# A change to a kernel

A Trainium2 kernel in raw Bass. Each change is traced through the code before it is run; then its result is given, and at the end why.

## The inputs

From the reference program:

~~~python
D_MODEL = 1024
BATCH = 1
SEQ = 512
DEPTH = 2
GRID_W = 64
CTX_LEN = 256
N_EVEN = (DEPTH + 1) // 2
N_ODD = DEPTH // 2
EPS = 1e-6
ML_HEADS = 4
ML_DK = 64
ML_DV = 128
ML_CHUNK = 64
SC_WIDTH = D_MODEL // 2
CONV_K = 3
HYB_SIZES = (ML_HEADS * ML_DK, ML_HEADS * ML_DK, ML_HEADS * ML_DV, ML_HEADS * ML_DV, 4 * ML_HEADS, SC_WIDTH, SC_WIDTH, SC_WIDTH)
HYB_IN = sum(HYB_SIZES)
HYB_OUT = ML_HEADS * ML_DV + SC_WIDTH
ATT_HEADS = 16
KV_HEADS = 4
HEAD_DIM = 64
ATT_IN = (ATT_HEADS + 2 * KV_HEADS) * HEAD_DIM
Q_BLOCK = 128
ROPE_THETA = 10000.0
MLP_HIDDEN = 4 * D_MODEL
MEM_LEN = 256
ROPE_THETA_2 = 500000.0
MLA_HEADS = 8
MLA_NOPE = 64
MLA_ROPE = 32
MLA_V = 64
MLA_Q_LORA = 384
MLA_KV_LORA = 256
DIFF_HEADS = 8
DIFF_D = 64
DIFF_ROT = DIFF_D // 4
MEM_HEADS = 4
MEM_HD = 128
N_BRANCH = 3
D_FF = 4 * D_MODEL
DEEPNORM_ALPHA = (2 * DEPTH) ** 0.25
DEEPNORM_BETA = (8 * DEPTH) ** -0.25
LN_EPS = 1e-5
MLA_OUT = MLA_HEADS * MLA_V
DIFF_QK = DIFF_HEADS * 2 * DIFF_D
def setup_inputs(seed=0):
    out = dict(first_inputs(seed))
    for name, value in second_inputs(seed + 1).items():
        if name != "x":
            out[name + "_2"] = value
    return out
def setup_inputs(seed=0):
    import zlib
    import numpy as np
    out = dict(_drawn_inputs(seed))
    spreads = {}
    factors = {'mlstm_norm_g': 5.931,
     'q_norm_g': 8.0,
     'k_norm_g': 8.0,
     'b_gate_2': 8.0,
     'mla_q_norm_2': 8.0,
     'mla_kv_norm_2': 8.0,
     'mla_w_uq_2': 3.527,
     'diff_lambda_2': 5.394,
     'diff_subln_2': 8.0}
    for name, (base, spread) in spreads.items():
        noise = np.random.default_rng([zlib.crc32(name.encode()), seed]).standard_normal(out[name].shape)
        drawn = base * np.exp(spread * noise) if base else spread * noise
        out[name] = __import__('jax').numpy.asarray(drawn.astype(out[name].dtype))
    for name, factor in factors.items():
        out[name] = (out[name] * factor).astype(out[name].dtype)
    return out
~~~

## The kernel

This version passes the check below. Parts that the changes do not touch are left out, as marked.

~~~python
from contextlib import ExitStack, contextmanager
import concourse.bass as bass
from concourse import mybir
F32, F32R, I32 = mybir.dt.float32, mybir.dt.float32r, mybir.dt.int32
ACT, ALU, AXX, AXXY = mybir.ActivationFunctionType, mybir.AluOpType, mybir.AxisListType.X, mybir.AxisListType.XY
P = 128
D, KT = 1024, 8
CTX, SEQ = 256, 512
TOK = CTX + SEQ
HALF = TOK // 2
X0 = CTX
EPS, LN_EPS = 1e-6, 1e-5
# ... lines 13 to 26 left out
    def next(self, n=1):
        self.k += n
        return self.base + self.k
# ... lines 30 to 34 left out
        self.scored, self.exps_done, self.maxima_ready, self.combined = Count(), Count(), Count(), Count()
        self.high_done, self.low_ready, self.raw_done, self.turned_ready = Count(), Count(), Count(), Count()
        self.operands_ready, self.values_ready = Count(), Count()
# ... lines 38 to 47 left out
    def __init__(self, done, entered, free=None):
        self.done, self.entered, self.free = done, entered, free
        self.at, self.count, self.uses = 0, Count(), [Count() for _ in range(4)]
# ... lines 51 to 67 left out
def repeat(eng, trips, tiles, n_tiles, counts=(), chain=None):
# ... lines 69 to 77 left out
    tiles.at = 0
    eng.sem_inc(tiles.entered, 1)
    with eng.Fori(0, trips) as i:
# ... lines 81 to 83 left out
        if chain:
            eng.wait_ge(chain[0], chain[1].base + chain[1].k)
            assert chain[1].k < chain[2], chain[1].k
            eng.sem_inc(chain[0], chain[2] - chain[1].k)
# ... lines 88 to 90 left out
    tiles.at = 0
    for (c, s), (b, k) in zip(pairs, starts):
        c.base, c.k = b, k + trips * s
def build(nc, a, out, n_blocks, extra):
    with ExitStack() as ctx:
# ... lines 96 to 99 left out
        psum = ctx.enter_context(nc.psum_tensor("psum", [P, 8, 512], F32))
        X = sb("X", [P, KT, TOK])
        Hh, Hl = sb("Hh", [P, KT, TOK], F32R), sb("Hl", [P, KT, TOK], F32R)
        Gh, Gl = sb("Gh", [P, KT, TOK], F32R), sb("Gl", [P, KT, TOK], F32R)
        raw = sb("raw", [P, 2, WORDS])
        Wh, Wl = sb("Wh", [P, 2, WORDS], F32R), sb("Wl", [P, 2, WORDS], F32R)
        M = sb("M", [P, 4096])
        hand = sb("hand", [P, 2, 512])
        Ph, Pl = sb("Ph", [P, 2, 512], F32R), sb("Pl", [P, 2, 512], F32R)
        Qh, Ql = sb("Qh", [P, 512], F32R), sb("Ql", [P, 512], F32R)
        Kh, Kl = sb("Kh", [P, TOK], F32R), sb("Kl", [P, TOK], F32R)
        Vh, Vl = sb("Vh", [P, 6, P], F32R), sb("Vl", [P, 6, P], F32R)
        diag = sb("diag", [P, 4, P])
        S0, S1 = sb("S0", [P, 512]), sb("S1", [P, 512])
# ... lines 114 to 134 left out
        bank_free = [sem(f"bank_free{b}") for b in range(4)]
# ... lines 136 to 138 left out
        for_pe, for_act = sem("for_pe"), sem("for_act")
# ... lines 140 to 146 left out
        scored, exps_done, maxima_ready, combined = sem("scored"), sem("exps_done"), sem("maxima_ready"), sem("combined")
        high_done, low_ready, raw_done, turned_ready = sem("high_done"), sem("low_ready"), sem("raw_done"), sem("turned_ready")
        operands_ready, values_ready = sem("operands_ready"), sem("values_ready")
# ... lines 150 to 193 left out
        def _(pool):
            pool.sem_inc(w_low, 2)
            with pool.Fori(0, n_blocks // 2) as i:
                for s in range(2):
                    pool.wait_ge(w_high, 2 * i + s + 1)
                    for q in range(4):
                        c = slice(q * WORDS // 4, (q + 1) * WORDS // 4)
                        last = pool.tensor_tensor(Wl[:, s, c], raw[:, s, c], Wh[:, s, c].bitcast(F32), ALU.subtract)
# ... lines 202 to 209 left out
    at = 0
# ... lines 211 to 217 left out
        lo, hi = max(t0, p0), min(t0 + n, p0 + pn)
# ... lines 219 to 227 left out
def latent_scratch(v):
    M = v["M"]
# ... lines 230 to 236 left out
def norm_scratch(v, at):
    M = v["M"]
# ... lines 239 to 251 left out
def act_program(nc, block, v, n_blocks, extra):
    X, M, hand, raw, Wh, psum, vec, lvec, sc, tab = (v[n] for n in ("X", "M", "hand", "raw", "Wh", "psum", "vec", "lvec", "sc", "tab"))
    S0, S1, D32 = v["S0"], v["S1"], v["D32"]
    handed, hand_free, a_chain, for_act = v["handed"], v["hand_free"], v["a_chain"], v["for_act"]
    @block.scalar
    def _(act):
# ... lines 258 to 309 left out
        def shifted_layer_norm(bcol, residual):
# ... lines 311 to 314 left out
            for k in range(KT):
                act.wait_ge(for_act, wants.next())
                bias = v["lvec"][:, bcol + k:bcol + k + 1]
                act.activation(v["Hh"][:, k, X0:TOK], scaled[k % 4], ACT.Identity, bias=bias).then_inc(handed, 1)
# ... lines 319 to 323 left out
        def shifted_rms(segs, layer, which, at=1024):
# ... lines 325 to 358 left out
        act.sem_inc(hand_free, 2)
# ... lines 360 to 377 left out
        for h in range(ML_HEADS):
            point = used_beside_ada(2, point)
            point = used_beside_ada(2, point)
            for group, n in ((0, CTX), (1, SEQ)):
                tiles.skip(2)
                for kt, dirs in ML_KEYS[group]:
                    act.wait_ge(for_act, wants.next())
                    for d in dirs:
                        lo, hi, dg = ml_range(group, kt, d)
                        S, j = (S0, 0) if d == "f" else (S1, 1)
                        bias = dict(bias=v["acol"][:, j, kt, h:h + 1])
# ... lines 389 to 419 left out
        diff_counts = DiffCounts()
# ... lines 421 to 436 left out
        act.sem_inc(v["exps_done"], 2)
# ... lines 438 to 443 left out
def second_act(act, v, tiles, used, used_centred, give, from_bank, loop, l, mlp, shifted_layer_norm, wants,
               next_weights, diff_counts):
    lvec, sc, psum = v["lvec"], v["sc"], v["psum"]
    def gate_from(b, i, m):
        at = LVEC["b_gate"] + i * KT + m
        from_bank(b, SEQ, ACT.Sigmoid, bias=lvec[:, at:at + 1])
    def gate(i, m):
# ... lines 451 to 475 left out
    from_bank(tiles.look(act), 4, ACT.Sqrt, scale=1.0 / 256, bias=sc[:, 60:61])
# ... lines 477 to 487 left out
    memory_act(act, v, tiles, next_weights, gate, diff_counts)
# ... lines 489 to 495 left out
def attention_views(v):
    flat = v["stage"].rearrange("p s c -> p (s c)")
    exps = [flat[:, 1536 * s:1536 * (s + 1)] for s in range(2)]
    k32, k2 = v["tab"][:, 0:TOK], v["tab"][:, TOK:2 * TOK]
    M = v["M"]
    q_raw, q_sq = ([M[:, (t + j) * SEQ:(t + j + 1) * SEQ] for j in range(2)] for t in (2, 4))
    v_raw = M[:, 6 * SEQ:6 * SEQ + TOK]
    soft = v["ada_sum"][:, 0, :]
    root_q = [[soft[:, 20 + 16 * p + 8 * t:28 + 16 * p + 8 * t] for t in range(2)] for p in range(2)]
    return exps, k32, k2, q_raw, q_sq, v_raw, soft[:, 12:14], soft[:, 14:16], soft[:, 16:18], soft[:, 52:66], root_q
def key_rows(wide, narrow, i, qt):
    q = slice(qt % 2 * P, (qt % 2 + 1) * P)
    return wide[:, 4 * i:4 * i + 4, q] if i < 2 else narrow[:].rearrange("p k (a q) -> p (k a) q", a=2)[:, :, q]
def attention_act(act, v, tiles, next_weights, counts):
    psum, vec = v["psum"], v["vec"]
# ... lines 511 to 519 stand in the diff
    def high_weights(u):
        for i in range(3):
            b = tiles.look(act)
            act.activation(key_rows(Gh, Ph, i, u % 4), psum[:, b, :].rearrange("p (k q) -> p k q", q=P),
                           ACT.Copy).then_inc(v["high_done"], 1)
    def high_output(g, t, half):
        b = tiles.look(act)
        mine, q = slice(64 * (g % 2), 64 * (g % 2) + 64), slice(X0 + 256 * half, X0 + 256 * half + 256)
        for a in range(2):
            act.activation(Gh[64 * a:64 * a + 64, 2 * g + t, q], psum[mine, b, 256 * a:256 * a + 256],
                           ACT.Copy).then_inc(v["high_done"], 1)
    def keys():
        for j in range(2):
            b = tiles.look(act)
            c = slice(j * HALF, (j + 1) * HALF)
            act.activation(k32[:, c], psum[:, b, 0:HALF], ACT.Copy)
            act.activation(k2[:, c], psum[:, b, 0:HALF], ACT.Square).then_inc(v["raw_done"], 1)
        next_weights()
    def queries(t):
        b = tiles.look(act)
        act.activation(q_raw[t], psum[:, b, :], ACT.Copy, scale=vec[:, VEC["qg"]:VEC["qg"] + 1])
# ... lines 541 to 547 left out
    def root(n):
        b = tiles.look(act)
        act.activation(roots[:, 0:n], psum[:, b, 0:n], ACT.Sqrt, scale=1.0 / 64, bias=v["sc"][:, 60:61]).then_inc(v["roots_done"], 1)
    def high_keys():
        act.activation(Kh[:], k32, ACT.Copy).then_inc(v["high_done"], 1)
    def high_queries(t):
        act.activation(Qh[:], q_raw[t], ACT.Copy).then_inc(v["high_done"], 1)
# ... lines 555 to 610 left out
def latent_act(act, v, tiles, from_bank, next_weights, gate_from, gate, counts):
    psum, X, stage, soft, S0 = (v[n] for n in ("psum", "X", "stage", "soft", "S0"))
    root_q = latent_scratch(v)[4]
    Hh, Gh, Kh, Qh, Vh = (v[n] for n in ("Hh", "Gh", "Kh", "Qh", "Vh"))
    def exps(n):
        s, j = n % 3, n % 2
        act.wait_ge(v["maxima_ready"], counts.maxima_ready.next())
# ... lines 618 to 624 left out
    def keys_and_raw_values(head):
        b = tiles.look(act)
        r = 4 + 2 * (head % 2)
        act.activation(Kh[0:64, 0:SEQ], psum[0:64, b, :], ACT.Copy).then_inc(v["high_done"], 1)
        act.activation(X[:, r:r + 2, 0:CTX], psum[:, b, :].rearrange("p (a t) -> p a t", t=CTX), ACT.Copy).then_inc(v["raw_done"], 1)
    def high_queries():
        act.wait_ge(v["turned_ready"], counts.turned_ready.next())
        act.activation(Qh[0:96, :], S0[0:96, :], ACT.Copy).then_inc(v["high_done"], 1)
# ... lines 633 to 639 left out
    def high_output(head):
        b = tiles.look(act)
        rows = slice(64 * (head % 2), 64 * (head % 2) + 64)
        act.activation(Gh[rows, head // 2, X0:TOK], psum[64:128, b, :], ACT.Copy).then_inc(v["high_done"], 1)
# ... lines 644 to 654 left out
    from_bank(tiles.look(act), 4, ACT.Sqrt, scale=1.0 / 384, bias=v["sc"][:, 60:61])
# ... lines 656 to 661 left out
        more, before = h < 7, h > 0
# ... lines 663 to 676 left out
        for qt in range(4):
# ... lines 678 to 687 left out
def diff_act(act, v, tiles, next_weights, gate_from, counts):
    psum, X, stage, soft, S0, S1 = (v[n] for n in ("psum", "X", "stage", "soft", "S0", "S1"))
    Hh, Gh, Kh, Qh, Vh = (v[n] for n in ("Hh", "Gh", "Kh", "Qh", "Vh"))
    def halves(x):
        return x.rearrange("p (a t) -> p a t", t=CTX)
    def exps(n):
        s, j = n % 3, n % 2
        act.wait_ge(v["maxima_ready"], counts.maxima_ready.next())
        for c in range(2):
            last = act.activation(stage[:, s, c * SEQ:(c + 1) * SEQ], psum[:, 4 + 2 * j + c, :], ACT.Exp,
                                  bias=soft[:, 4 * j + c:4 * j + c + 1], accum_out=soft[:, 4 * j + 2 + c:4 * j + 3 + c])
        last.then_inc(v["exps_done"], 1)
    def take_raw(c, scale=1.0):
        b = tiles.look(act)
        act.activation(X[:, 2 * c:2 * c + 2, 0:CTX], halves(psum[:, b, :]), ACT.Copy, scale=scale).then_inc(v["raw_done"], 1)
# ... lines 703 to 707 left out
    def high_turned(c):
        act.wait_ge(v["turned_ready"], counts.turned_ready.next())
        act.activation(halves((Qh[:], Kh[:, 0:SEQ])[c]), X[:, 2 * c:2 * c + 2, 0:CTX], ACT.Copy).then_inc(v["high_done"], 1)
# ... lines 711 to 716 left out
    def high_memory():
        act.activation(halves(Qh[:]), X[:, 0:2, 0:CTX], ACT.Copy).then_inc(v["high_done"], 1)
        act.activation(Kh[:, 0:CTX], X[:, 2, 0:CTX], ACT.Copy).then_inc(v["high_done"], 1)
    def output():
        b = tiles.look(act)
        act.activation(S0[:], psum[:, b, :], ACT.Copy)
        act.activation(S1[:], psum[:, b, :], ACT.Square).then_inc(v["output_done"], 1)
    def roots():
        b = tiles.look(act)
        act.activation(soft[:, 8:12], psum[:, b, 0:4], ACT.Sqrt, scale=1.0 / P, bias=v["sc"][:, 61:62]).then_inc(v["roots_done"], 1)
    def high_output(head):
        act.wait_ge(v["scaled"], counts.scaled.next())
        act.activation(Gh[:, head, X0:TOK], S0[:], ACT.Copy).then_inc(v["high_done"], 1)
    for h in range(8):
        more, before = h < 7, h > 0
# ... lines 732 to 774 left out
def memory_act(act, v, tiles, next_weights, gate, counts):
    psum, X, stage, soft, sc = (v[n] for n in ("psum", "X", "stage", "soft", "sc"))
    Hh, Gh, Kh, Qh, Vh = (v[n] for n in ("Hh", "Gh", "Kh", "Qh", "Vh"))
    def exps(h):
        for i in range(2):
            act.wait_ge(v["maxima_ready"], counts.maxima_ready.next())
            for a in range(2):
                c, q = 4 * (h % 2) + 2 * i + a, 2 * i + a
                last = act.activation(stage[:, h % 3, q * CTX:(q + 1) * CTX], psum[:, 4 + 2 * (h % 2) + i, a * CTX:(a + 1) * CTX], ACT.Exp,
                                      bias=soft[:, c:c + 1], accum_out=sc[:, 20 + c:21 + c])
# ... lines 785 to 787 left out
    def high_queries():
        b = tiles.look(act)
        act.activation(Qh[:], psum[:, b, :], ACT.Copy, scale=P ** -0.5).then_inc(v["high_done"], 1)
# ... lines 791 to 825 left out
def pe_program(nc, block, v, n_blocks):
    Hh, Hl, Gh, Gl, Wh, Wl = (v[n] for n in ("Hh", "Hl", "Gh", "Gl", "Wh", "Wl"))
    Ph, Pl, Qh, Ql, Kh, Kl, Vh, Vl = (v[n] for n in ("Ph", "Pl", "Qh", "Ql", "Kh", "Kl", "Vh", "Vl"))
    psum, S0, S1, M, tab, diag, onesr = (v[n] for n in ("psum", "S0", "S1", "M", "tab", "diag", "onesr"))
    ones, bones, ident, rot0, rot1, rot2 = (v[n] for n in ("ones", "bones", "ident", "rot0", "rot1", "rot2"))
    @block.tensor
    def _(pe):
        tiles = Tiles(v["tile_done"], v["loops_entered"], v["bank_free"])
        n_block, low, ready, acc = [0], Count(2), Count(), Count()
        p_slot = [0]
        def weights(width=P):
            s = n_block[0] % 2
            n_block[0] += 1
            pe.wait_ge(v["w_low"], low.next())
# ... lines 840 to 877 left out
        H, G = (Hh, Hl), (Gh, Gl)
# ... lines 879 to 882 left out
        def spread(bank, diag):
            wait_ready()
            pe.matmul(psum[:, bank, :], ones, diag, start=True, stop=True).then_inc(v["spread_done"], 1)
# ... lines 886 to 891 left out
        def layer_stats():
# ... lines 893 to 896 left out
            column_sums(b, 4, S1).then_inc(v["tile_done"], 1)
# ... lines 898 to 900 left out
        def rms_stats(segs, at=1024):
# ... lines 902 to 941 left out
        def ada_products(q):
            b = tiles.take(pe)
            for j in range(2):
# ... lines 945 to 954 left out
                for k in range(KT):
                    rows = slice(32 * (k % 4), 32 * (k % 4) + 32)
# ... lines 957 to 990 left out
        for h in range(ML_HEADS):
# ... lines 992 to 1003 left out
            for group, g0, n in ((0, 0, CTX), (1, X0, SEQ)):
# ... lines 1005 to 1009 left out
                total = sum(len(dirs) for _, dirs in steps)
                pe.wait_ge(v["acc_free"], acc.next())
                def values(kt, d, count):
# ... lines 1013 to 1017 left out
                    c, first, last = slice(lo, hi), d not in started, count
# ... lines 1019 to 1021 left out
                    pe.matmul(psum[:, 6 + j, c], onesr[:], Pl[:, s, c], start=False, stop=last).then_inc(v["acc_done"], 1)
# ... lines 1023 to 1052 left out
        diff_counts = DiffCounts()
# ... lines 1054 to 1095 left out
def attention_pe(pe, v, tiles, weights, project, project_first, mm3, exact, counts):
    psum, hand, ident, ones, bones, rot0 = (v[n] for n in ("psum", "hand", "ident", "ones", "bones", "rot0"))
    H, G, Ph, Pl = (v["Hh"], v["Hl"]), (v["Gh"], v["Gl"]), v["Ph"], v["Pl"]
    Qh, Ql, Kh, Kl, Vh, Vl = (v[n] for n in ("Qh", "Ql", "Kh", "Kl", "Vh", "Vl"))
    exp, k32, k2, q_raw, q_sq, v_raw = attention_views(v)[:6]
    keys_scaled = Count()
    def scores(g, u):
# ... lines 1103 to 1105 left out
        if u % 4 == 0:
            pe.wait_ge(v["operands_ready"], counts.operands_ready.next())
        for c in range(2):
            k = slice(c * HALF, (c + 1) * HALF)
            for i, (x, y) in enumerate(((Qh, Kh), (Qh, Kl), (Ql, Kh))):
                for a in range(2):
                    rows = slice(64 * a, 64 * a + 64)
                    mm = pe.matmul(psum[:, 4 + 2 * a + c, 0:HALF], x[rows, q], y[rows, k], start=i == 0, stop=i == 2)
                    if i == 2:
                        mm.then_inc(v["scored"], 1)
    def turned_weights(u):
        for i in range(3):
            b = tiles.take(pe)
            if i == 0:
                pe.wait_ge(v["combined"], counts.combined.next(2))
# ... lines 1121 to 1130 left out
        dst = psum[:, b, :].rearrange("p (a q) -> p a q", a=2)
# ... lines 1132 to 1145 left out
        at = 0
# ... lines 1147 to 1150 left out
        for qt in range(4):
# ... lines 1152 to 1216 left out
def latent_pe(pe, v, tiles, weights, project, mm3, exact, cq, n_block, query_sums, counts):
    psum, X, stage, S0, ident, rot1 = (v[n] for n in ("psum", "X", "stage", "S0", "ident", "rot1"))
    Hh, Hl, Qh, Ql, Kh, Kl, Vh, Vl = (v[n] for n in ("Hh", "Hl", "Qh", "Ql", "Kh", "Kl", "Vh", "Vl"))
    Ph, Pl, Wh, Wl = (v[n] for n in ("Ph", "Pl", "Wh", "Wl"))
    def scores(n):
        j = n % 2
        pe.wait_ge(v["exps_done"], counts.exps_done.next())
        for c in range(2):
            q = slice((2 * j + c) * P, (2 * j + c + 1) * P)
            mm3(psum[:, 4 + 2 * j + c, :], (Qh[0:96, q], Ql[0:96, q]), (Kh[0:96, 0:SEQ], Kl[0:96, 0:SEQ]),
                True, True).then_inc(v["scored"], 1)
# ... lines 1228 to 1247 left out
        for tt in range(4):
            mm = pe.transpose(psum[:, b, tt * P:(tt + 1) * P], X[:, 4 + 2 * (head % 2) + tt // 2, tt % 2 * P:(tt % 2 + 1) * P], ident)
        mm.then_inc(v["tile_done"], 1)
    def turned_weights(n):
        for c in range(2):
            b = tiles.take(pe)
            pe.wait_ge(v["combined"], counts.combined.next())
# ... lines 1255 to 1262 left out
        dst = psum[:, b, :].rearrange("p (a t) -> p a t", a=2)
# ... lines 1264 to 1275 left out
    for h in range(8):
        more, before = h < 7, h > 0
        pe.wait_ge(v["operands_ready"], counts.operands_ready.next())
# ... lines 1279 to 1301 left out
def diff_pe(pe, v, tiles, weights, project, mm3, exact, counts):
    psum, X, stage, S1, diag = (v[n] for n in ("psum", "X", "stage", "S1", "diag"))
    Hh, Hl, Qh, Ql, Kh, Kl, Vh, Vl = (v[n] for n in ("Hh", "Hl", "Qh", "Ql", "Kh", "Kl", "Vh", "Vl"))
    ones, ident, rot2 = v["ones"], v["ident"], v["rot2"]
    def scores(n):
        j, q = n % 2, slice(n % 4 * P, (n % 4 + 1) * P)
        pe.wait_ge(v["exps_done"], counts.exps_done.next())
        for i, (x, y) in enumerate(((Qh, Kh), (Qh, Kl), (Ql, Kh))):
            for c in range(2):
                rows = slice(64 * c, 64 * c + 64)
                mm = pe.matmul(psum[:, 4 + 2 * j + c, :], x[rows, q], y[rows, 0:SEQ], start=i == 0, stop=i == 2)
                if i == 2:
                    mm.then_inc(v["scored"], 1)
    def turned_weights(n, b=None):
        b = tiles.take(pe) if b is None else b
        pe.wait_ge(v["combined"], counts.combined.next())
# ... lines 1318 to 1326 left out
        for tt in range(4):
# ... lines 1328 to 1333 left out
        dst = psum[:, b, :].rearrange("p (a t) -> p a t", a=2)
# ... lines 1335 to 1340 left out
        for qt in range(4):
# ... lines 1342 to 1348 left out
    def values_around(n):
        (turned, turned_use), (b, use) = tiles.reserve(), tiles.reserve()
        pe.wait_ge(v["bank_free"][b], use)
        w = weights()
        for k in range(KT):
            if k == KT // 2:
                pe.wait_ge(v["bank_free"][turned], turned_use)
# ... lines 1356 to 1363 left out
        for tt in range(2):
# ... lines 1365 to 1372 left out
    for h in range(8):
        more, before = h < 7, h > 0
        pe.wait_ge(v["operands_ready"], counts.operands_ready.next())
# ... lines 1376 to 1403 left out
def memory_pe(pe, v, tiles, weights, project, mm3, counts):
    psum, X, stage, ident = (v[n] for n in ("psum", "X", "stage", "ident"))
    H, G = (v["Hh"], v["Hl"]), (v["Gh"], v["Gl"])
    Qh, Ql, Kh, Kl, Vh, Vl = (v[n] for n in ("Qh", "Ql", "Kh", "Kl", "Vh", "Vl"))
    def scores(h):
        pe.wait_ge(v["operands_ready"], counts.operands_ready.next())
        pe.wait_ge(v["exps_done"], counts.exps_done.next())
        for i in range(2):
# ... lines 1412 to 1414 left out
            mm.then_inc(v["scored"], 1)
    def turned_weights(h):
        for i in range(2):
            b = tiles.take(pe)
            pe.wait_ge(v["combined"], counts.combined.next(2))
# ... lines 1420 to 1428 left out
        dst = psum[:, b, :].rearrange("p (a t) -> p a t", a=2)
# ... lines 1430 to 1436 left out
        for tt in range(2):
# ... lines 1438 to 1456 left out
def branch(pe, tools, H, G, paired, between=None):
    tiles, weights, project, wait_ready, mm3, psum, tile_done = tools
    for m in range(0, KT, 2):
        begun = m == 0 and between
# ... lines 1461 to 1465 left out
        if begun:
# ... lines 1467 to 1469 left out
            def half(w, j):
# ... lines 1471 to 1492 left out
def dve_program(nc, block, v, a, out):
    X, M, tab, hand, psum, S0, S1 = (v[n] for n in ("X", "M", "tab", "hand", "psum", "S0", "S1"))
    Hh, Hl, Gh, Gl, Kh, Kl, Qh, Ql, Vh, Vl, Ph, Pl = (v[n] for n in ("Hh", "Hl", "Gh", "Gl", "Kh", "Kl", "Qh", "Ql", "Vh", "Vl", "Ph", "Pl"))
# ... lines 1496 to 1499 left out
    def _(dve):
# ... lines 1501 to 1504 left out
        def do(ins):
            ins.then_inc(chain_sem, 1)
            dve.wait_ge(chain_sem, chain.next())
        def tt(dst, x, y, op):
            do(dve.tensor_tensor(dst, x, y, op))
        def ts(dst, x, s0, op0, s1=None, op1=None):
            do(dve.tensor_scalar(dst, x, s0, s1, op0, op1) if op1 else dve.tensor_scalar(dst, x, s0, None, op0))
        def stt(dst, x, s, y, op0, op1):
            do(dve.scalar_tensor_tensor(out=dst, in0=x, scalar=s, in1=y, op0=op0, op1=op1))
        def cp(dst, x):
            do(dve.tensor_copy(dst, x))
        def split(hi, lo, x):
            cp(hi, x)
            tt(lo, x, hi.bitcast(F32), ALU.subtract)
        def split_to(hi, lo, x):
            ts(hi, x, 1.0, ALU.mult)
            tt(lo, x, hi.bitcast(F32), ALU.subtract)
# ... lines 1522 to 1524 left out
            slot[0] += 1
            return hand[p, s, 0:n]
        def give_back():
            dve.sem_inc(v["hand_free"], 1)
        def look():
            b = tiles.look(dve)
# ... lines 1531 to 1536 stand in the diff
            dve.sem_inc(v["for_act"], 1)
        def loop(trips, n_tiles, n_hand, n_pv=0, links=512, more=()):
            return repeat(dve, trips, tiles, n_tiles, [(took, n_hand), (pv, n_pv)] + list(more), (chain_sem, chain, links))
        def rstd_of(dst, n, p=slice(0, P)):
            do(dve.reciprocal(dst, take(n, p)))
            give_back()
        def bank_rstd(dst, n):
# ... lines 1544 to 1546 left out
        def add_squares(k, segs):
            for S, (t0, n) in zip((S0, S1), segs):
# ... lines 1549 to 1554 left out
        def rms(segs, layer, which, at=1024):
# ... lines 1556 to 1704 left out
        dve.sem_inc(v["acc_done"], 2)
        dve.sem_inc(v["acc_free"], 1)
# ... lines 1707 to 1719 left out
        def sum_ada(q):
# ... lines 1721 to 1723 left out
            dve.sem_inc(v["ada_summed"], 1)
# ... lines 1725 to 1781 left out
        for h in range(ML_HEADS):
# ... lines 1783 to 1799 left out
            for group, g0, n in ((0, 0, CTX), (1, X0, SEQ)):
# ... lines 1801 to 1833 left out
                dve.sem_inc(v["acc_free"], 1)
# ... lines 1835 to 1857 left out
            for j, (t0_, n) in enumerate(ALL_SEGS):
                b = look()
                for lo, hi, c in parts_of(t0_, n):
                    off = 1 if c == 1 else 3
                    tt(cu[:, lo + off:hi + off], psum[:, b, lo - t0_:hi - t0_], (S0, S1)[j][:, lo - t0_:hi - t0_], ALU.mult)
# ... lines 1863 to 1865 left out
            for p0, pn, c in PARTS:
# ... lines 1867 to 1869 left out
                ts(yy, cu[:, off - 1:off - 1 + pn], w[0], ALU.mult)
                stt(yy, cu[:, off:off + pn], w[1], yy, ALU.mult, ALU.add)
                stt(yy, cu[:, off + 1:off + 1 + pn], w[2], yy, ALU.mult, ALU.add)
            for t0_, n in ALL_SEGS:
# ... lines 1874 to 1877 left out
                split(Gh[:, 4 + h, t0_:t0_ + n], Gl[:, 4 + h, t0_:t0_ + n], yy)
                ada(point)
                point += 1
        for_pe()
        add_gated_squared(ALL_SEGS, 2)
        rms(ALL_SEGS, 0, 1)
        mlp(ALL_SEGS, 5)
        add_gated_squared(ALL_SEGS, 5)
# ... lines 1886 to 1892 stand in the diff
            ang, q = v["stage"][:, j, 0:SEQ], v["stage"][:, j, SEQ:2 * SEQ]
            ts(ang, M[:, 512:1024], vec[:, VEC["inv"] + j:VEC["inv"] + j + 1], ALU.mult)
            ts(q, ang, 1.0 / TWO_PI, ALU.mult)
            ts(q, q, ROUND, ALU.add)
            ts(q, q, ROUND, ALU.subtract)
        def reduced(j):
            ang, q = v["stage"][:, j, 0:SEQ], v["stage"][:, j, SEQ:2 * SEQ]
            for part in TWO_PI_PARTS:
                stt(ang, q, -part, ang, ALU.mult, ALU.add)
            ts(ang, ang, PI_BELOW, ALU.min, -PI_BELOW, ALU.max)
            for_act()
        def quarter_turned(j):
            ang = v["stage"][:, j, 0:SEQ]
            dve.wait_ge(v["sines"], 2 * j + 1)
            stt(ang, ang, -1.0, ang, ALU.mult, ALU.max)
            ts(ang, ang, -1.0, ALU.mult, TWO_PI / 4, ALU.add)
            for_act()
        def signed(j):
            sine = tab[:, (2 * j + 1) * SEQ:(2 * j + 2) * SEQ]
            ts(sine, sine, vec[:, VEC["sign"] + j:VEC["sign"] + j + 1], ALU.mult)
# ... lines 1913 to 1939 left out
        dve.sem_inc(v["layer_used"], 1)
        diff_counts.exps_done.next(2)
        with loop(2, SECOND_TILES, 192 + 2 * KT - 72 - 32 + 3 - 8, 0, links=8192, more=diff_counts.per_layer("dve") + [(spread, 7)]) as l:
            dve.wait_ge(v["layer_loaded"], 64 + 16 * l)
            kv, kv_sq, q_sq, kv_diag, root_q, root_kv = latent_scratch(v)
            cosM, sinM, cosD, sinD = (tab[:, t * SEQ:(t + 1) * SEQ] for t in range(4))
            neg_lam, gain = sc[:, 18:19], sc[:, 19:20]
# ... lines 1947 to 2002 left out
            def gate(b=None):
# ... lines 2004 to 2007 left out
            def branch(n, begun, beside=None):
                for m in range(0, KT, 2):
                    es = begun if m == 0 else None
                    if not es:
                        gates = [look(), look()]
                    for j in range(2):
# ... lines 2014 to 2018 left out
                        else:
                            tt(S0[:], psum[:, b, :], e, ALU.mult)
                            tt(dst, dst, S0[:], ALU.add)
                        give_back()
                        free(b)
                        if not es:
# ... lines 2025 to 2034 stand in the diff
            for m in range(KT):
                split(Gh[:, m, X0:TOK], Gl[:, m, X0:TOK], M[:, m * SEQ:(m + 1) * SEQ])
                for_pe()
            for m in range(KT):
                b = look()
                stt(X[:, m, X0:TOK], X[:, m, X0:TOK], ALPHA, psum[:, b, :], ALU.mult, ALU.add)
                free(b)
                centred_sums(m)
            layer_norm(LVEC["ln1_g"], LVEC["ln1_b"], True)
            mlp(X_SEGS, None)
            for m in range(KT):
                add_gated(m, X_SEGS, None)
# ... lines 2047 to 2053 stand in the diff
    cosA, sinA = M[:, 0:SEQ], M[:, SEQ:2 * SEQ]
# ... lines 2055 to 2090 stand in the diff
            dve.wait_ge(v["raw_done"], counts.raw_done.next())
            free(b)
    def inverse_roots(g, t):
        b = look()
        dve.wait_ge(v["roots_done"], counts.roots_done.next())
        free(b)
        n = 14 if t == 0 else 8
        do(dve.reciprocal(roots[:, 0:n], roots[:, 0:n]))
        ts(root_q[g % 2][t], roots[:, n - 8:n], 64 ** -0.5, ALU.mult)
        if t == 0:
            dve.tensor_tensor(diag, ident.unsqueeze(1).broadcast_to([P, 6, P]), roots[:, 0:6].unsqueeze(2).broadcast_to([P, 6, P]),
                              ALU.mult).then_inc(v["diag_ready"], 1)
    def scale_keys():
        for j in range(2):
            b = look()
            k = k32[:, j * HALF:(j + 1) * HALF]
            stt(k, k, vec[:, VEC["kg"]:VEC["kg"] + 1], psum[:, b, 0:HALF], ALU.mult, ALU.mult)
            free(b)
# ... lines 2109 to 2125 stand in the diff
            high()
            tt(Vl[:, c:c + n, :], psum[:, b, 0:n * P].rearrange("p (k d) -> p k d", d=P), Vh[:, c:c + n, :].bitcast(F32), ALU.subtract)
            free(b)
        dve.sem_inc(v["values_ready"], 1)
    raw_taken(2)
    raw_taken()
# ... lines 2132 to 2135 left out
    turn(k32[:, X0:TOK])
    turn(q_raw[0])
    dve.sem_inc(v["turned_ready"], 1)
    inverse_roots(0, 1)
    low_keys()
    low_queries(0)
    low_values()
    for g in range(4):
        more = g < 3
        for u in range(8):
# ... lines 2146 to 2160 left out
            if u == 0:
                turn(q_raw[1])
# ... lines 2163 to 2166 left out
            if more:
# ... lines 2168 to 2174 left out
                if u == 5:
                    turn(k32[:, X0:TOK])
                if u == 6:
                    turn(q_raw[0])
                    inverse_roots(g + 1, 1)
                    if g == 1:
# ... lines 2181 to 2187 stand in the diff
    sinM, cosM, sinD, cosD = tables
    def maxima(n):
        j = n % 2
        dve.wait_ge(v["scored"], counts.scored.next(2))
        largest = soft[:, 4 * j:4 * j + 2]
        do(dve.tensor_reduce(largest, psum[:, 4 + 2 * j:6 + 2 * j, :], AXX, ALU.max, negate=True))
        dve.tensor_tensor(largest, largest, root_q[:, 2 * j:2 * j + 2], ALU.mult).then_inc(v["maxima_ready"], 1)
    def divide(n):
# ... lines 2196 to 2198 left out
        do(dve.reciprocal(over, over))
        for c in range(2):
            e = stage[:, s, c * SEQ:(c + 1) * SEQ]
            dve.tensor_scalar(e, e, over[:, c:c + 1], None, ALU.mult).then_inc(v["combined"], 1)
    def high():
        dve.wait_ge(v["high_done"], counts.high_done.next())
    def raw_done():
        dve.wait_ge(v["raw_done"], counts.raw_done.next())
    def raw_queries():
        b = look()
        raw_done()
        free(b)
# ... lines 2211 to 2218 stand in the diff
    def low_keys():
# ... lines 2220 to 2231 stand in the diff
        tt(Vl[:, 0:4, :], psum[:, b, :].rearrange("p (a d) -> p a d", d=P), Vh[:, 0:4, :].bitcast(F32), ALU.subtract)
        free(b)
        dve.sem_inc(v["values_ready"], 1)
    def low_weights(qt):
# ... lines 2236 to 2249 stand in the diff
        b = look()
        tt(twin(2), psum[:, b, :].rearrange("p (a t) -> p a t", t=CTX), sinD.rearrange("p (a t) -> p a t", t=CTX), ALU.mult)
        free(b)
        tt(twin(c), twin(c), cosD.rearrange("p (a t) -> p a t", t=CTX), ALU.mult)
        tt(twin(c), twin(c), twin(2), ALU.add)
        dve.sem_inc(v["turned_ready"], 1)
    def low_twin(c):
        high()
        hi, lo = (x.rearrange("p (a t) -> p a t", t=CTX) for x in ((Qh[:], Ql[:]), (Kh[:, 0:SEQ], Kl[:, 0:SEQ]))[c])
        tt(lo, twin(c), hi.bitcast(F32), ALU.subtract)
    def twin_operands():
        low_twin(0)
        low_twin(1)
        dve.sem_inc(v["operands_ready"], 1)
    raw_queries()
    raw_queries()
    query_roots()
    rotate()
    high()
    tt(Ql[0:96, :], S0[0:96, :], Qh[0:96, :].bitcast(F32), ALU.subtract)
    low_keys()
    dve.sem_inc(v["operands_ready"], 1)
    raw_queries()
    begun = []
    for h in range(8):
        more, before = h < 7, h > 0
        maxima(2 * h)
        maxima(2 * h + 1)
        divide(2 * h)
        if more:
            raw_queries()
        divide(2 * h + 1)
        if not more:
            begun.append(gate())
        if before:
            low_output(h - 1)
        if more:
            rotate()
            low_keys()
# ... lines 2289 to 2291 left out
        for qt in range(4):
            low_weights(qt)
        dve.sem_inc(v["low_ready"], 1)
    raw_queries()
    for_pe()
    low_output(7)
    for_pe()
    begun.append(gate())
    rotate_twin(0)
# ... lines 2301 to 2307 stand in the diff
        return x.rearrange("p (a t) -> p a t", t=CTX)
    sinD, cosD = (halves(x) for x in tables)
    turned = X[:, 4:6, 0:CTX]
    diag = v["diag"][:]
    def maxima(n):
        j = n % 2
        dve.wait_ge(v["scored"], counts.scored.next(2))
        dve.tensor_reduce(soft[:, 4 * j:4 * j + 2], psum[:, 4 + 2 * j:6 + 2 * j, :], AXX, ALU.max,
                          negate=True).then_inc(v["maxima_ready"], 1)
    def combine(n):
# ... lines 2318 to 2320 left out
        do(dve.reciprocal(over, over))
        tt(over[:, 1:2], over[:, 1:2], neg_lam, ALU.mult)
        first, second = stage[:, s, 0:SEQ], stage[:, s, SEQ:2 * SEQ]
        ts(first, first, over[:, 0:1], ALU.mult)
        dve.scalar_tensor_tensor(out=first, in0=second, scalar=over[:, 1:2], in1=first, op0=ALU.mult,
                                 op1=ALU.add).then_inc(v["combined"], 1)
    def high():
        dve.wait_ge(v["high_done"], counts.high_done.next())
# ... lines 2329 to 2344 stand in the diff
        tt(raw, raw, turned, ALU.add)
        dve.sem_inc(v["turned_ready"], 1)
    def low_turned(c):
        high()
        hi, lo = ((Qh[:], Ql[:]), (Kh[:, 0:SEQ], Kl[:, 0:SEQ]))[c]
        tt(halves(lo), X[:, 2 * c:2 * c + 2, 0:CTX], halves(hi).bitcast(F32), ALU.subtract)
    def low_memory():
        high()
        tt(halves(Ql[:]), X[:, 0:2, 0:CTX], halves(Qh[:]).bitcast(F32), ALU.subtract)
        high()
        tt(Kl[:, 0:CTX], X[:, 2, 0:CTX], Kh[:, 0:CTX].bitcast(F32), ALU.subtract)
    def low_values(b, n=4):
        high()
        tt(Vl[:, 0:n, :], psum[:, b, 0:n * P].rearrange("p (a d) -> p a d", d=P), Vh[:, 0:n, :].bitcast(F32), ALU.subtract)
        free(b)
        dve.sem_inc(v["values_ready"], 1)
    def diag_of_roots(b):
# ... lines 2362 to 2364 left out
        do(dve.reciprocal(roots, roots))
        dve.tensor_tensor(diag, ident.unsqueeze(1).broadcast_to([P, 4, P]), roots.unsqueeze(2).broadcast_to([P, 4, P]),
                          ALU.mult).then_inc(v["diag_ready"], 1)
    def scale_output(b):
        stt(S0[:], S0[:], gain, psum[:, b, :], ALU.mult, ALU.mult)
        free(b)
        dve.sem_inc(v["scaled"], 1)
# ... lines 2372 to 2374 left out
    def operands_complete():
        dve.sem_inc(v["operands_ready"], 1)
    for h in range(8):
        more, before = h < 7, h > 0
# ... lines 2379 to 2418 left out
        else:
            low_memory()
            operands_complete()
            first = gate()
# ... lines 2423 to 2435 left out
def memory_dve(dve, v, look, free, do, tt, ts, stt, gate, for_pe, counts):
    psum, stage, soft, sc = (v[n] for n in ("psum", "stage", "soft", "sc"))
    Hh, Hl, Gh, Gl, Kh, Kl, Qh, Ql, Vh, Vl = (v[n] for n in ("Hh", "Hl", "Gh", "Gl", "Kh", "Kl", "Qh", "Ql", "Vh", "Vl"))
    def maxima(h):
        for i in range(2):
            c = 4 * (h % 2) + 2 * i
            dve.wait_ge(v["scored"], counts.scored.next())
            dve.tensor_reduce(soft[:, c:c + 2], psum[:, 4 + 2 * (h % 2) + i, :].rearrange("p (a k) -> p a k", k=CTX), AXX, ALU.max,
                              negate=True).then_inc(v["maxima_ready"], 1)
    def divide(h):
# ... lines 2446 to 2448 left out
        for q in range(4):
            e = stage[:, h % 3, q * CTX:(q + 1) * CTX]
            dve.tensor_scalar(e, e, over[:, q:q + 1], None, ALU.mult).then_inc(v["combined"], 1)
    def low(dst, src, hi):
        dve.wait_ge(v["high_done"], counts.high_done.next())
        tt(dst, src, hi.bitcast(F32), ALU.subtract)
    def low_queries():
# ... lines 2456 to 2459 left out
        dve.sem_inc(v["operands_ready"], 1)
    def low_keys():
        b = look()
        low(Kl[:, 0:CTX], psum[:, b, 0:CTX], Kh[:, 0:CTX])
        free(b)
# ... lines 2465 to 2468 left out
    def low_values():
# ... lines 2470 to 2472 left out
        dve.sem_inc(v["values_ready"], 1)
    def low_weights(h, i):
        b = look()
        at = slice(4 * (h % 2) + i, 4 * (h % 2) + 4, 2)
# ... lines 2477 to 2482 left out
    begun = []
    for h in range(4):
# ... lines 2485 to 2495 left out
        dve.sem_inc(v["low_ready"], 1)
# ... lines 2497 to 2508 left out
def weight_blocks(w):
    import numpy as np
    def block(m, cols, rows=slice(None), width=P):
# ... lines 2512 to 2549 left out
    for l in range(2):
# ... lines 2551 to 2571 left out
        first = branch(0, slice(0, 512), True)
# ... lines 2573 to 2670 left out
~~~

## The check

Each version is built for the chip and then run in the instruction-level simulator with its race detector on. The run must end, and the outputs must be finite and agree with the reference within bounds. A version can fail by a data race, a semaphore race, a deadlock, NaN or inf, wrong values, a read of memory that it has not written, or a refusal by the build. The simulator fills memory that was never written with NaN and refuses most reads of bytes that still belong to an earlier tile.

## Change 1, to the kernel above

~~~diff
--- before.py
+++ after.py
@@ -511,9 +511,9 @@
     Gh, Ph, Kh, Qh, Vh = (v[n] for n in ("Gh", "Ph", "Kh", "Qh", "Vh"))
     exp, k32, k2, q_raw, q_sq, v_raw, neg, bias, total, roots, root_q = attention_views(v)
     def exps(g, u):
-        act.wait_ge(v["maxima_ready"], counts.maxima_ready.next())
         t, qt = u // 4, u % 4
         for a in range(2):
+            act.wait_ge(v["maxima_ready"], counts.maxima_ready.next())
             e = exp[u % 2][:, TOK * a:TOK * (a + 1)].rearrange("p (c k) -> p c k", c=2)
             act.activation(e, psum[:, 4 + 2 * a:6 + 2 * a, 0:HALF], ACT.Exp, scale=root_q[g % 2][t][:, 2 * qt + a:2 * qt + a + 1],
                            bias=bias[:, a:a + 1], accum_out=total[:, a:a + 1]).then_inc(v["exps_done"], 1)
@@ -1531,6 +1531,8 @@
             return b
         def free(b):
             dve.sem_inc(v["bank_free"][b], 1)
+        def tt_last(b, dst, x, y, op):
+            dve.tensor_tensor(dst, x, y, op).then_inc(v["bank_free"][b], 1)
         def for_pe():
             dve.sem_inc(v["for_pe"], 1)
         def for_act():
@@ -1886,7 +1888,7 @@
         rms(ALL_SEGS, 1, 0)
         dve.wait_ge(v["layer_loaded"], 16)
         diff_counts = DiffCounts()
-        attention_dve(dve, v, look, free, do, tt, ts, stt, diff_counts)
+        attention_dve(dve, v, look, free, do, tt, tt_last, ts, stt, diff_counts)
         for_pe()
         for_act()
         def angles(j):
@@ -2025,10 +2027,10 @@
                             free(gates[j])
                     if beside and m == 0:
                         beside()
-            begun, twin_operands = latent_dve(dve, v, look, free, do, tt, ts, (sinM, cosM, sinD, cosD), root_q,
+            begun, twin_operands = latent_dve(dve, v, look, free, do, tt, tt_last, ts, (sinM, cosM, sinD, cosD), root_q,
                                               lambda: inverse_roots(root_q), gate, for_pe, diff_counts)
             branch(0, begun, twin_operands)
-            begun = diff_dve(dve, v, look, free, do, tt, ts, stt, (sinD, cosD), neg_lam, gain, gate, for_pe, diff_counts)
+            begun = diff_dve(dve, v, look, free, do, tt, tt_last, ts, stt, (sinD, cosD), neg_lam, gain, gate, for_pe, diff_counts)
             branch(1, begun)
             begun = memory_dve(dve, v, look, free, do, tt, ts, stt, gate, for_pe, diff_counts)
             branch(2, begun)
@@ -2047,7 +2049,7 @@
                 centred_sums(m)
             layer_norm(LVEC["ln2_g"], LVEC["ln2_b"], False)
             dve.sem_inc(v["layer_used"], 1)
-def attention_dve(dve, v, look, free, do, tt, ts, stt, counts):
+def attention_dve(dve, v, look, free, do, tt, tt_last, ts, stt, counts):
     psum, vec, S0, ident, M = (v[n] for n in ("psum", "vec", "S0", "ident", "M"))
     Gh, Gl, Ph, Pl, Kh, Kl, Qh, Ql, Vh, Vl = (v[n] for n in ("Gh", "Gl", "Ph", "Pl", "Kh", "Kl", "Qh", "Ql", "Vh", "Vl"))
     exp, k32, k2, q_raw, q_sq, v_raw, neg, bias, total, roots, root_q = attention_views(v)
@@ -2055,36 +2057,37 @@
     diag = v["hand"][:].rearrange("p s c -> p (s c)")[:, 0:TOK].rearrange("p (b q) -> p b q", q=P)
     def maxima(g, u):
         t, qt = u // 4, u % 4
-        dve.wait_ge(v["scored"], counts.scored.next(4))
         for a in range(2):
+            dve.wait_ge(v["scored"], counts.scored.next(3 if a == 0 else 1))
             do(dve.tensor_reduce(neg[:, a:a + 1], psum[:, 4 + 2 * a:6 + 2 * a, 0:HALF], AXXY, ALU.max, negate=True))
-        tt(bias, neg, root_q[g % 2][t][:, 2 * qt:2 * qt + 2], ALU.mult)
-        dve.sem_inc(v["maxima_ready"], 1)
+            dve.tensor_tensor(bias[:, a:a + 1], neg[:, a:a + 1], root_q[g % 2][t][:, 2 * qt + a:2 * qt + a + 1],
+                              ALU.mult).then_inc(v["maxima_ready"], 1)
     def combine(u):
         dve.wait_ge(v["exps_done"], counts.exps_done.next(2))
         do(dve.reciprocal(total, total))
         for a in range(2):
             e = exp[u % 2][:, TOK * a:TOK * (a + 1)]
-            ts(e, e, total[:, a:a + 1], ALU.mult)
-            dve.sem_inc(v["combined"], 1)
+            dve.tensor_scalar(e, e, total[:, a:a + 1], None, ALU.mult).then_inc(v["combined"], 1)
     def high(n=1):
         dve.wait_ge(v["high_done"], counts.high_done.next(n))
     def low_weights(u):
         for i in range(3):
             b = look()
             high()
-            tt(key_rows(Gl, Pl, i, u % 4), psum[:, b, :].rearrange("p (k q) -> p k q", q=P),
-               key_rows(Gh, Ph, i, u % 4).bitcast(F32), ALU.subtract)
-            free(b)
+            low, bank = key_rows(Gl, Pl, i, u % 4), psum[:, b, :].rearrange("p (k q) -> p k q", q=P)
+            if i < 2:
+                tt_last(b, low, bank, key_rows(Gh, Ph, i, u % 4).bitcast(F32), ALU.subtract)
+            else:
+                tt(low, bank, key_rows(Gh, Ph, i, u % 4).bitcast(F32), ALU.subtract)
+        free(b)
         dve.sem_inc(v["low_ready"], 1)
     def low_output(g, t, half):
         b = look()
         mine, q = slice(64 * (g % 2), 64 * (g % 2) + 64), slice(X0 + 256 * half, X0 + 256 * half + 256)
         high(2)
-        for a in range(2):
-            rows = slice(64 * a, 64 * a + 64)
-            tt(Gl[rows, 2 * g + t, q], psum[mine, b, 256 * a:256 * a + 256], Gh[rows, 2 * g + t, q].bitcast(F32), ALU.subtract)
-        free(b)
+        rows = slice(0, 64), slice(64, P)
+        dve.tensor_tensor(Gl[rows[0], 2 * g + t, q], psum[mine, b, 0:256], Gh[rows[0], 2 * g + t, q].bitcast(F32), ALU.subtract)
+        tt_last(b, Gl[rows[1], 2 * g + t, q], psum[mine, b, 256:512], Gh[rows[1], 2 * g + t, q].bitcast(F32), ALU.subtract)
     def raw_taken(n=1):
         for _ in range(n):
             b = look()
@@ -2109,17 +2112,15 @@
         dve.sem_inc(v["keys_scaled"], 1)
     def turn(x):
         b = look()
-        tt(S0[:], psum[:, b, :], sinA, ALU.mult)
-        free(b)
+        tt_last(b, S0[:], psum[:, b, :], sinA, ALU.mult)
         tt(x, x, cosA, ALU.mult)
         tt(x, x, S0[:], ALU.add)
     def low_keys():
         high()
-        tt(Kl[:], k32, Kh[:].bitcast(F32), ALU.subtract)
+        dve.tensor_tensor(Kl[:], k32, Kh[:].bitcast(F32), ALU.subtract)
     def low_queries(t):
         high()
-        tt(Ql[:], q_raw[t], Qh[:].bitcast(F32), ALU.subtract)
-        dve.sem_inc(v["operands_ready"], 1)
+        dve.tensor_tensor(Ql[:], q_raw[t], Qh[:].bitcast(F32), ALU.subtract).then_inc(v["operands_ready"], 1)
     def low_values():
         for c, n in ((0, 4), (4, 2)):
             b = look()
@@ -2181,7 +2182,7 @@
                         raw_taken(2)
     low_weights(7)
     low_output(3, 1, 1)
-def latent_dve(dve, v, look, free, do, tt, ts, tables, root_q, query_roots, gate, for_pe, counts):
+def latent_dve(dve, v, look, free, do, tt, tt_last, ts, tables, root_q, query_roots, gate, for_pe, counts):
     psum, stage, soft, S0, S1 = (v[n] for n in ("psum", "stage", "soft", "S0", "S1"))
     Hh, Hl, Gh, Gl, Kh, Kl, Qh, Ql, Vh, Vl = (v[n] for n in ("Hh", "Hl", "Gh", "Gl", "Kh", "Kl", "Qh", "Ql", "Vh", "Vl"))
     X = v["X"]
@@ -2211,8 +2212,7 @@
     def rotate():
         b = look()
         r = slice(64, 96)
-        tt(S1[r, :], psum[r, b, :], sinM[r, :], ALU.mult)
-        free(b)
+        tt_last(b, S1[r, :], psum[r, b, :], sinM[r, :], ALU.mult)
         tt(S0[r, :], S0[r, :], cosM[r, :], ALU.mult)
         tt(S0[r, :], S0[r, :], S1[r, :], ALU.add)
         dve.sem_inc(v["turned_ready"], 1)
@@ -2220,12 +2220,10 @@
         b = look()
         high()
         raw_done()
-        tt(Kl[0:64, 0:SEQ], psum[0:64, b, :], Kh[0:64, 0:SEQ].bitcast(F32), ALU.subtract)
-        free(b)
+        tt_last(b, Kl[0:64, 0:SEQ], psum[0:64, b, :], Kh[0:64, 0:SEQ].bitcast(F32), ALU.subtract)
     def low_queries():
         high()
-        tt(Ql[0:96, :], S0[0:96, :], Qh[0:96, :].bitcast(F32), ALU.subtract)
-        dve.sem_inc(v["operands_ready"], 1)
+        dve.tensor_tensor(Ql[0:96, :], S0[0:96, :], Qh[0:96, :].bitcast(F32), ALU.subtract).then_inc(v["operands_ready"], 1)
     def low_values():
         b = look()
         high()
@@ -2236,14 +2234,20 @@
         b = look()
         high()
         at = (slice(None), slice(qt // 2, KT, 2), slice(qt % 2 * P, (qt % 2 + 1) * P))
-        tt(Hl[at], psum[:, b, :].rearrange("p (a q) -> p a q", q=P), Hh[at].bitcast(F32), ALU.subtract)
-        free(b)
+        if qt < 3:
+            tt_last(b, Hl[at], psum[:, b, :].rearrange("p (a q) -> p a q", q=P), Hh[at].bitcast(F32), ALU.subtract)
+        else:
+            tt(Hl[at], psum[:, b, :].rearrange("p (a q) -> p a q", q=P), Hh[at].bitcast(F32), ALU.subtract)
+            free(b)
     def low_output(head):
         b = look()
         high()
         rows = slice(64 * (head % 2), 64 * (head % 2) + 64)
-        tt(Gl[rows, head // 2, X0:TOK], psum[64:128, b, :], Gh[rows, head // 2, X0:TOK].bitcast(F32), ALU.subtract)
-        free(b)
+        if head < 7:
+            tt_last(b, Gl[rows, head // 2, X0:TOK], psum[64:128, b, :], Gh[rows, head // 2, X0:TOK].bitcast(F32), ALU.subtract)
+        else:
+            tt(Gl[rows, head // 2, X0:TOK], psum[64:128, b, :], Gh[rows, head // 2, X0:TOK].bitcast(F32), ALU.subtract)
+            free(b)
     def twin(c):
         return X[:, 2 * c:2 * c + 2, 0:CTX]
     def rotate_twin(c):
@@ -2301,7 +2305,7 @@
     rotate_twin(1)
     low_values()
     return begun, twin_operands
-def diff_dve(dve, v, look, free, do, tt, ts, stt, tables, neg_lam, gain, gate, for_pe, counts):
+def diff_dve(dve, v, look, free, do, tt, tt_last, ts, stt, tables, neg_lam, gain, gate, for_pe, counts):
     psum, X, stage, soft, S0, ident = (v[n] for n in ("psum", "X", "stage", "soft", "S0", "ident"))
     Hh, Hl, Gh, Gl, Kh, Kl, Qh, Ql, Vh, Vl = (v[n] for n in ("Hh", "Hl", "Gh", "Gl", "Kh", "Kl", "Qh", "Ql", "Vh", "Vl"))
     def halves(x):
@@ -2329,16 +2333,17 @@
     def low_weights(qt, b):
         high()
         at = (slice(None), slice(qt // 2, KT, 2), slice(qt % 2 * P, (qt % 2 + 1) * P))
-        tt(Hl[at], psum[:, b, :].rearrange("p (a q) -> p a q", q=P), Hh[at].bitcast(F32), ALU.subtract)
-        free(b)
-        if qt == 3:
+        if qt < 3:
+            tt_last(b, Hl[at], psum[:, b, :].rearrange("p (a q) -> p a q", q=P), Hh[at].bitcast(F32), ALU.subtract)
+        else:
+            tt(Hl[at], psum[:, b, :].rearrange("p (a q) -> p a q", q=P), Hh[at].bitcast(F32), ALU.subtract)
+            free(b)
             dve.sem_inc(v["low_ready"], 1)
     def raw_taken(b):
         dve.wait_ge(v["raw_done"], counts.raw_done.next())
         free(b)
     def turned_part(b):
-        tt(turned, halves(psum[:, b, :]), sinD, ALU.mult)
-        free(b)
+        tt_last(b, turned, halves(psum[:, b, :]), sinD, ALU.mult)
     def rotate(c):
         raw = X[:, 2 * c:2 * c + 2, 0:CTX]
         tt(raw, raw, cosD, ALU.mult)
~~~

### Trace

1. The diff, hunk by hunk.
- `attention_act.exps`: the `maxima_ready` wait moves inside the `a` loop, two waits per unit.
- New `tt_last`: a `tensor_tensor` with `then_inc(bank_free[b], 1)` and no chain link.
- Three call sites and signatures pass `tt_last` on.
- Attention `maxima`: `scored` waits of 3 and 1; `bias[:, a]` is written per half with `maxima_ready` attached. `combine`: `combined` attached, chain links dropped.
- Attention `low_weights`, `low_output`: `Gl`, `Pl`; banks freed by `tt_last`; some writes unchained.
- `turn`: `S0` written by `tt_last`. `low_keys`: `Kl` written with no increment. `low_queries`: `Ql` carries `operands_ready`.
- Latent `rotate` (`S1[64:96]`), `low_keys` (`Kl[0:64]`), `low_queries`, `low_weights` (`Hl`), `low_output` (`Gl`).
- Diff `low_weights` (`Hl`), `turned_part` (`X[:, 4:6, 0:CTX]`).

2. `scored` in attention. PE runs `for c`, `for i`, `for a` into bank `4 + 2 * a + c`, and increments at `i == 2`. Per unit the increments are: 1 for bank 4, 2 for bank 6, 3 for bank 5, 4 for bank 7. Half `a = 0` reduces `psum[:, 4:6]`, so it needs increments 1 and 3; `next(3)` waits for base + 3. Half `a = 1` reads banks 6 and 7 and waits for base + 4. Unit 0 waits for 3 and 4, unit 1 for 7 and 8, unit 31 for 127 and 128, all relative to the base. Can value 3 come from other matmuls? The Trainium skill, TensorE: Matmul & The Clock Gate, states that matmuls start and end in program order, so the third increment is bank 5. The only matmul still open is into bank 7, which the first reduce does not read. The total of 4 per unit is unchanged.

3. `maxima_ready` in attention. DVE now increments twice per unit and ACT waits twice with `next()`: 64 increments, 64 waits. The counter lives in the ACT's `diff_counts`, so later phases start from base + 64, which matches the 64 increments. Both increments ride on DVE instructions, and between them lies `do(dve.tensor_reduce(...))` for `a = 1`. The wait for 2u + 1 is thus met by the `bias[:, 0:1]` write alone.

4. Does ACT on half 0 collide with DVE on half 1? ACT reads banks 4 and 5, `bias[:, 0]`, and writes `total[:, 0]` and `exp[u % 2][:, 0:768]`. DVE reads banks 6 and 7 and writes `neg[:, 1]`, `bias[:, 1]`. From `attention_views`, `neg` is `soft[:, 12:14]`, `bias` is `14:16`, `total` is `16:18`. The columns are 14 and 16 against 13 and 15, disjoint. ACT reads banks 4 and 5 only after the chained reduce over them, because the `bias` instruction is issued after that chain wait. `neg[:, a]` is read after its `do`. The overwrite of `bias` in the next unit depends on PE's wait before `scores`, in lines 1103 to 1105, which are left out.

5. `combine`. The reciprocal stays chained; each `tensor_scalar` increments `combined` on completion, two per unit, and PE waits `combined.next(2)`. A hazard is new: these instructions read `total[:, a]`, and ACT's next `accum_out` overwrites it. ACT waits on `maxima_ready`, raised by a later DVE instruction behind a chained reduce. The order of `maxima` and `combine` inside the unit loop is in lines 2146 to 2160, left out, so this stays open.

6. `low_weights`, attention. Trips `i = 0, 1` free their bank on completion of the reader. Trip `i = 2` is chained, and `free(b)` after the loop frees the last `b`. That gives three frees for three `look()` calls. `low_ready` follows the chain wait on trip 2. The writes of trips 0 and 1 are earlier in DVE's FIFO queue, and PE is a different engine waiting behind a later completed instruction. The latent and diff versions free four banks for `qt = 0..3` with the last chained before `low_ready`. Latent `low_output(7)` is chained before `for_pe()`. Counts balance in all three.

7. `turn`, at its first call `turn(k32[:, X0:TOK])` in the attention prologue:
- `tt_last(b, S0[:], psum[:, b, :], sinA, ALU.mult)` writes `S0`; its only increment goes to `bank_free[b]`, on which PE waits, not DVE.
- `tt(x, x, cosA, ALU.mult)` increments `chain_sem`, and DVE waits for that value.
- `tt(x, x, S0[:], ALU.add)` reads `S0`.
Is this same-engine read-after-write ordered? No wait names the writer. The wait names the instruction directly behind it on the same engine. The Trainium skill, VectorE: DVE Perf Modes, states that a same-engine read-after-write is unsafe with no semaphore between consecutive ops, and that a semaphore or one intervening DVE op removes the stale read. Here both an intervening op and a wait on its completion stand between writer and reader. The queue is strict FIFO, so the chain wait on the cosine product is what covers `S0`. The next `turn(q_raw[0])` rewrites `S0` after the chained add has finished.

8. Latent `rotate` has the same three lines on `S1[64:96]`, and both SBUF inputs of the add start at partition 64. Diff `turned_part` writes `turned`; `rotate(c)` then chains the cosine product before `tt(raw, raw, turned, ALU.add)`. The order of those calls is in lines 2379 to 2418, left out; inside `rotate` the chained product always precedes the add.

9. `low_keys`, attention, has no increment at all. In the prologue `low_queries(0)` follows it directly and carries `operands_ready`, which PE awaits at `u % 4 == 0` before reading `Kl` and `Ql`. One increment per call, as before. It also reads `k32` and `Kh`, which ACT rewrites later behind DVE signals. In the latent prologue `low_keys()` is followed by `dve.sem_inc(v["operands_ready"], 1)`. Before the change a chain wait stood between them. Now `tt_last` writes `Kl[0:64, 0:SEQ]` and the `sem_inc` follows with no wait at all.

10. That pair in full: `tt(Ql[0:96, :], ...)` is chained; `low_keys()` does `look`, `high()`, `raw_done()`, then `tt_last(b, Kl[0:64, 0:SEQ], ...)`; then the bare `sem_inc`. The Trainium skill, PSUM — Partial Sum Buffer, warns that an increment on a sequencer instruction can fire once earlier work is dispatched, before it completes. So `operands_ready` can rise while `Kl` is being written. PE at `h = 0` runs `pe.wait_ge(v["operands_ready"], ...)`, and `scores(0)` reads `Kl[0:96, 0:SEQ]` through `mm3` after a wait on `exps_done`, which comes from ACT. The write's own increment goes to `bank_free[b]`; `scores` writes bank 4 and 5 and takes no tile. Lines 1279 to 1301 are left out, and no printed wait ties the PE read to the DVE write.

11. Remaining: chain links only decrease, so `chain[1].k < chain[2]` holds. The last attention `low_output(3, 1, 1)` is also unchained and is followed by `for_pe()`, a bare `sem_inc`, so `Gl` has the same gap toward PE. No space or operand types change.

12. Weighing. Counts balance, so no deadlock is expected. Two bare increments now follow unchained writes: `for_pe()` after the last `Gl` write of attention, met first, and `operands_ready` after the latent `Kl` write. In both, PE's read is released without the write's completion. The forecast is a data race on `Gl`, or else on `Kl`.

Verdict before the run: it fails with a data race (chance of passing: 14 in 100).

### Result

The version failed with a data race.

~~~text
RaceCondition: Single-core race (core 0)
READ(Gl) without proper synchronization with prior op WRITE(Gl) which is DVE instruction #1536, but this READ is only synchronized with DVE instructions through #1535.
Prior Instruction I-23681 : DVE TensorTensor wait:S[high_done]>=144 out=[dt.float32r@Gl_set+5888:[[6144, 64], [1, 256]]] in=[dt.float32@psum_set+262144:[[4096, 64], [1, 256]], dt.float32@Gh_set+5888:[[6144, 64], [1, 256]]] op=AluOpType.subtract 
Current Instruction I-7587 :  PE Matmult out=[dt.float32@psum_set+512:[[4096, 128], [1, 512]]] in=[dt.float32r@Gl_set+5632:[[6144, 128], [1, 512]], dt.float32r@Wh_set+1920:[[2048, 128], [1, 128]]] start_tensor_calc=False stop_tensor_calc=False tile_size=(128, 128) tile_position=(0, 0) 
~~~

## Trying a fix

Step 11 names it. #1536 writes Gl+5888, rows 0 to 63 of `low_output(3, 1, 1)`; `for_pe()` follows with no wait, and PE, synchronized through #1535, reads Gl+5632. Step 10's Kl write is the same slip. Each needs a chain wait before its bare increment.

~~~diff
--- before.py
+++ after.py
@@ -2088,5 +2088,9 @@
         rows = slice(0, 64), slice(64, P)
         dve.tensor_tensor(Gl[rows[0], 2 * g + t, q], psum[mine, b, 0:256], Gh[rows[0], 2 * g + t, q].bitcast(F32), ALU.subtract)
-        tt_last(b, Gl[rows[1], 2 * g + t, q], psum[mine, b, 256:512], Gh[rows[1], 2 * g + t, q].bitcast(F32), ALU.subtract)
+        if (g, t, half) != (3, 1, 1):
+            tt_last(b, Gl[rows[1], 2 * g + t, q], psum[mine, b, 256:512], Gh[rows[1], 2 * g + t, q].bitcast(F32), ALU.subtract)
+        else:
+            tt(Gl[rows[1], 2 * g + t, q], psum[mine, b, 256:512], Gh[rows[1], 2 * g + t, q].bitcast(F32), ALU.subtract)
+            free(b)
     def raw_taken(n=1):
         for _ in range(n):
@@ -2221,5 +2225,6 @@
         high()
         raw_done()
-        tt_last(b, Kl[0:64, 0:SEQ], psum[0:64, b, :], Kh[0:64, 0:SEQ].bitcast(F32), ALU.subtract)
+        tt(Kl[0:64, 0:SEQ], psum[0:64, b, :], Kh[0:64, 0:SEQ].bitcast(F32), ALU.subtract)
+        free(b)
     def low_queries():
         high()
~~~

The chain wait on the second half of the last Gl pair covers both halves in DVE order before `for_pe()`. The Kl write is likewise complete before `operands_ready`. Each bank still gets one free per look, and the restored `Kl` links were within 8192 before the change. The remaining risk is a later fault in the latent or diff phase, where left-out lines order the unchained Hl, Gl and X writes; the printed calls show chained work behind them, so a pass is likely. Chance of passing: 84 in 100.

The patched version passed the check.

The run confirms that no race is left in the simulator; the patched version was not run on a chip. Both hunks ran together, so the `Kl` one is not proven alone. The patch cures the fault. "Each needs a chain wait" is too strong: a signal carried by the write itself would also serve. The patch gives up `tt_last` for the last `Gl` write and at every latent `low_keys` call, likely more than the prologue needs.

## Why change 1 failed

The rule is the one cited in step 10: a sequencer-side increment waits for dispatch of earlier instructions, not their completion. Before the change both `Gl` writes were `tt`, whose `chain_sem` wait stood before `for_pe()`, and the latent `Kl` write was protected in the same way. A chip is therefore exposed too: PE can read stale `Gl`; whether the timing hits is not run.

The trace in hindsight. Step 11 decided it, under the rule set out in step 10; step 12 ranked it first.

Step 11 rested on left-out lines for PE's read of `Gl`, which the message supplies. Step 10 rested on left-out PE lines for `Kl`; the failing run stopped earlier, so that race was never shown, though the patched version closes the gap. Steps 4, 5 and 8 left orders open in unprinted lines; those lines stand unchanged in the patched version, which settles them for the simulator only. Steps 6, 7 and 9 inferred completion from FIFO order; the checker accepted that, with no chip run.

To carry over. When a change removes the self-wait after an engine's write or moves its increment to another semaphore, follow the engine's stream, including past the function's return, to the signal that releases an engine which reads or overwrites those bytes. If that signal is a bare `sem_inc`, check that a wait on the completion of the write, or of a later instruction in that engine's in-order queue, or an explicit drain of that engine, still stands before it. The closing call after the loop and the prologue call are where it went missing here.
